# A change to a kernel

A Trainium2 kernel in raw Bass. Each change is traced through the code before it is run; then its result is given, and at the end why.

## The inputs

From the reference program:

~~~python
D_MODEL = 1024
BATCH = 1
SEQ = 256
DEPTH = 2
N_MIXERS = 2
D_FF = 2816
HG_HEADS = 8
HG_KEY = D_MODEL // HG_HEADS
HG_VAL = D_MODEL // HG_HEADS
HG_CHUNK = 64
FOX_HEADS = 16
FOX_HEAD_DIM = D_MODEL // FOX_HEADS
Q_BLOCK = 128
N_HG_LAYERS = (DEPTH + 1) // 2
N_FOX_LAYERS = DEPTH // 2
EPS = 1e-6
MASK_VALUE = -1e30
MIN_GATE = 1e-30
N_MEM = 256
N_MIXERS_2 = 3
HEAD_DIM = 64
MIX_HEADS = 12
MIX_WIDTH = MIX_HEADS * HEAD_DIM
XA_HEADS = 4
XA_WIDTH = XA_HEADS * HEAD_DIM
OUT_IN = MIX_WIDTH + XA_WIDTH
ROPE_THETA = 500000.0
ROT_DIM = HEAD_DIM // 4
LN_EPS = 1e-5
RMS_EPS = 1e-6
DEEPNORM_ALPHA = (2.0 * DEPTH) ** 0.25
DEEPNORM_BETA = (8.0 * DEPTH) ** -0.25
NSA_KV_HEADS = 4
NSA_GROUP = MIX_HEADS // NSA_KV_HEADS
NSA_KV_WIDTH = NSA_KV_HEADS * HEAD_DIM
CMP_LEN = 32
CMP_STRIDE = 16
CMP_HIDDEN = 128
SEL_BLOCK = 64
SEL_TOPK = 16
WINDOW = 512
NSA_QBLOCK = 32
NSA_IN = MIX_WIDTH + 6 * NSA_KV_WIDTH + 3 * MIX_HEADS + XA_WIDTH
MLA_Q_RANK = 256
MLA_KV_RANK = 128
def setup_inputs(seed=0):
    out = dict(first_inputs(seed))
    for name, value in second_inputs(seed + 1).items():
        if name != "x":
            out[name + "_2"] = value
    return out
def setup_inputs(seed=0):
    import zlib
    import numpy as np
    out = dict(_drawn_inputs(seed))
    spreads = {}
    factors = {'fox_q_norm_g': 6.041,
     'fox_k_norm_g': 5.54,
     'nsa_cmp_pe_2': 7.529,
     'mla_q_norm_2': 8.0,
     'mla_kv_norm_2': 8.0,
     'moe_b_grp_2': 8.0,
     'moe_b_exp_2': 8.0}
    for name, (base, spread) in spreads.items():
        noise = np.random.default_rng([zlib.crc32(name.encode()), seed]).standard_normal(out[name].shape)
        drawn = base * np.exp(spread * noise) if base else spread * noise
        out[name] = __import__('jax').numpy.asarray(drawn.astype(out[name].dtype))
    for name, factor in factors.items():
        out[name] = (out[name] * factor).astype(out[name].dtype)
    return out
~~~

## The kernel

This version passes the check below. Parts that the changes do not touch are left out, as marked.

~~~python
from contextlib import ExitStack
import numpy as np
import concourse.bass as bass
from concourse import mybir
F32 = mybir.dt.float32
F32R = mybir.dt.float32r
BF16 = mybir.dt.bfloat16
I32 = mybir.dt.int32
U32 = mybir.dt.uint32
ALU = mybir.AluOpType
ACT = mybir.ActivationFunctionType
X_AXIS = mybir.AxisListType.X
ds = bass.ds
P = 128
D = 1024
KD = D // P
T = 256
TT = T // P
FF = 2816
HG_H, HG_CHUNK = 8, 64
FOX_H, HD = 16, 64
NSA_H, NSA_KV, GROUP = 12, 4, 3
N_CMP, CMP_STRIDE, CMP_LEN = 15, 16, 32
XA_H = 4
MLA_H, MLA_K, MLA_NOPE, MLA_ROPE = 12, 96, 64, 32
# ... lines 26 to 34 left out
ARENA = 17408
NSA_ROT, NSA_THETA = 16, 500000.0
MLA_THETA = 10000.0
C_IDENT, C_ONES, C_EPS, C_LNEPS = 0, 128, 256, 257
C_ROTN, C_ROTM = 258, 386
C_CAUSAL = 514
C_CMPADD, C_CMPMUL = 898, 928
C_LEVEL = 958
C_RESET = C_LEVEL + 1024
C_INVN, C_INVM = C_RESET + 256, C_RESET + 257
# ... lines 45 to 51 left out
def constants():
# ... lines 53 to 56 left out
    for first, half, at in [(0, 8, C_ROTN), (64, 8, C_ROTN), (64, 16, C_ROTM)]:
# ... lines 58 to 66 left out
    for n in range(7):
        L = 1 << n
# ... lines 69 to 74 left out
    for first in (0, 64):
# ... lines 76 to 89 left out
    def inc(self, ins):
        ins.then_inc(self.sem, 1)
        self.n += 1
        return self.n
    def wait(self, eng, n=None):
        eng.wait_ge(self.sem, self.n if n is None else n)
# ... lines 96 to 101 left out
    def plan(self, dmas):
        n = len(self.targets)
        self.landed[n % SLOTS] += 16 * dmas
        self.targets.append(self.landed[n % SLOTS])
        return n
# ... lines 107 to 114 left out
        self.psum = psum
# ... lines 116 to 118 left out
    def plan(self, *names):
        for name in names:
            b = len(self.number) % 4
            self.own[b] += 1
            self.plan_by(name, self.ready[b], self.own[b])
# ... lines 124 to 128 left out
    def claim(self, pe, name):
        n = self.number[name]
        if n >= 4:
            pe.wait_ge(self.free[n % 4], n // 4)
        return self.at(name)
    def filled(self, ins, name):
        ins.then_inc(self.ready[self.number[name] % 4], 1)
    def wait(self, eng, name):
        eng.wait_ge(*self.done_at[name])
        return self.at(name)
    def read(self, ins, name):
        ins.then_inc(self.free[self.number[name] % 4], 1)
    def release(self, eng, name):
        eng.sem_inc(self.free[self.number[name] % 4], 1)
    def wait_read(self, eng, name):
        n = self.number[name]
        eng.wait_ge(self.free[n % 4], n // 4 + 1)
R_NORM, R_LB, R_HGN, R_LNG, R_LNB, R_FQ, R_FK, R_MQ, R_MKV, N_ROWS = 0, 48, 56, 57, 89, 121, 122, 123, 125, 126
class Core:
    def __init__(self, ctx, nc, a):
# ... lines 149 to 171 left out
        with ExitStack() as split:
            split.enter_context(nc.sbuf_tensor("before_units", [P, ARENA + 4 * KD * T], F32))
            self.more_units = split.enter_context(nc.sbuf_tensor("more_units", [P, 2, 2, 2 * T], F32))
        self.arena = f32("arena", [P, ARENA])
        self.wide = f32("wide", [P, 2, KD, T])
# ... lines 177 to 184 left out
        self.plan = f32("moe_plan", [1, 2], I32)
# ... lines 186 to 192 left out
        self.psum = ctx.enter_context(nc.psum_tensor("banks", [P, 8, 512], F32))
        self.acc = self.psum[:, 0:4, :].rearrange("p b (h t) -> p (b h) t", h=2)
        self.banks = Banks(ctx, nc, self.psum)
# ... lines 196 to 235 left out
        self.act_seq, self.dve_seq, self.pool_seq = Counted(s("act_seq")), Counted(s("dve_seq")), Counted(s("pool_seq"))
# ... lines 237 to 255 left out
    def keep_busy(self, pe, out, n, cols=512):
        for _ in range(n):
            pe.matmul(out[:, 0:cols], self.zeros[:, 0:P], self.zeros[:, 0:cols], start=True, stop=True, skip_group_check=True)
    def const(self, at, n, p=P):
        return self.c[0:p, at:at + n]
    @property
    def ident(self):
# ... lines 263 to 266 left out
class Start:
    def __init__(self, k):
        self.k = k
        self.fill = k.ring.plan(1)
        self.rows = k.cat.rearrange("p k t -> p (k t)")[:, 0:P]
        self.pe_rows = k.cat.rearrange("p k t -> p (k t)")[0:32, P:2 * P]
# ... lines 273 to 284 left out
        for at, n, src in [
            (R_NORM, 48, a["norm_g"].rearrange("l n (k p) -> (l n k) p", p=P)),
            (R_LB, 8, a["hg_lb_logits"].rearrange("l (k p) -> (l k) p", p=P)),
            (R_HGN, 1, a["hg_out_norm_g"]),
            (R_LNG, 32, a["ln_g_2"].rearrange("l n (k p) -> (l n k) p", p=P)),
            (R_LNB, 32, a["ln_b_2"].rearrange("l n (k p) -> (l n k) p", p=P)),
# ... lines 291 to 294 left out
        for half in (0, HD):
# ... lines 296 to 303 left out
        for dst, src in k.small_loads():
# ... lines 305 to 321 left out
    def dve(self, dve):
        k, b = self.k, self.k.banks
        for q in range(4):
            src = b.wait(dve, f"x{q}")
            ins = dve.tensor_copy(k.x[:, 2 * q:2 * q + 2, :].rearrange("p k t -> p (k t)"), src)
# ... lines 327 to 339 left out
        self.k, self.row, self.i, self.turn, self.first = k, row, k.norms, k.x_turns, k.xn_tiles
# ... lines 341 to 359 left out
        src = k.banks.wait(act, f"norm{self.i}")[:, 0:T]
# ... lines 361 to 372 left out
class Ffn:
# ... lines 374 to 377 left out
        self.j0, self.split, self.norm, self.turn = k.steps, k.splits, k.norms, k.x_turns
# ... lines 379 to 392 left out
        k, r, half = self.k, self.k.ring, self.body // 2
# ... lines 394 to 422 left out
        half = slice(part * KD * P, (part + 1) * KD * P)
# ... lines 424 to 509 left out
        k, at = self.k, (part * KD + kk) * P
# ... lines 511 to 613 left out
    def dve_input(self, dve):
        k = self.k
        for c in range(4):
            if not self.j0 and c == 2:
                self.dve_first_gate(dve)
            for kk in (2 * c, 2 * c + 1):
                dve.wait_ge(k.xs_hi, self.hi0 + kk + 1)
                ins = dve.scalar_tensor_tensor(out=k.x_lo[:, kk], in0=k.x[:, kk], scalar=self.gain(kk),
# ... lines 622 to 727 left out
class Mixer:
    block_fill = None
    following = None
    def plan_blocks(self, blocks, per_fill=3):
        self.block_fill = self.block_fill or {}
        for at in range(0, len(blocks), per_fill):
            some = blocks[at:at + per_fill]
            n = self.k.ring.plan(len(some))
            for i, (name, src) in enumerate(some):
                self.block_fill[name] = (n, i, src)
    def sp_blocks(self, eng, names=None):
        k, last = self.k, None
        for n, i, src in [self.block_fill[name] for name in names or self.block_fill]:
# ... lines 741 to 746 left out
    def block(self, name):
        n, i, src = self.block_fill[name]
        width = src.shape[1]
        return n, self.k.ring.slot(n)[:, i * 2048:i * 2048 + KD * width].rearrange("p (k n) -> p k n", k=KD)
# ... lines 751 to 754 left out
    def plan_pieces(self, fill, w, cols, per):
        k, made = self.k, []
        for kk in range(0, KD, per):
            made.append(k.n_pieces)
            self.piece_list.append((k.n_pieces, fill, w[:, kk:kk + per, cols]))
            k.n_pieces += 1
        return made
    def plan_columns(self, name, source, parts):
        fill, w = source
        self.jobs[name] = [(self.plan_pieces(fill, w, slice(at, at + n), 4), n, to) for at, n, to in parts]
        self.plan_done([name], name)
    def plan_rows(self, names, fill, w, width):
        self.jobs[names[0]] = (self.plan_pieces(fill, w, slice(0, width), min(KD, PIECE // width)), width)
        self.plan_done(names, names[0])
    def plan_done(self, banks, job):
        k = self.k
        for name in banks:
            k.banks.plan_by(name, k.piece_used, PIECES + k.n_pieces)
        self.job_end[job] = len(self.piece_list)
    def plan_split(self):
        self.piece_list, self.jobs, self.job_end, self.act_at, self.dve_at = [], {}, {}, 0, 0
# ... lines 776 to 787 left out
    def pe_tile(self, pe, out, made, n, x, split=None):
        for i, m in enumerate(made):
            per = KD // len(made)
            hi, lo = self.piece_parts(m, per, n)
            pe.wait_ge(self.k.piece_lo, m + 1)
            for j in range(per):
                kk = i * per + j
                if split is not None and kk % 2 == 0:
                    pe.wait_ge(self.k.xs_lo, 4 * split + kk // 2 + 1)
                last = self.pe_three(pe, out, (hi[:, j], lo[:, j]), (x[0][:, kk], x[1][:, kk]), kk == 0, kk == KD - 1)
            last.then_inc(self.k.piece_used, 1)
    def pe_columns(self, pe, name, split=None):
        k = self.k
        out = k.banks.claim(pe, name)
        for made, n, to in self.jobs[name]:
            self.pe_tile(pe, out[0:n, to:to + T], made, n, (k.half[1], k.half[0]), split)
    def pe_rows(self, pe, names):
        k = self.k
        made, width = self.jobs[names[0]]
        per = KD // len(made)
        banks = [k.banks.claim(pe, name) for name in names]
        outs = [banks[0][:, 0:width], banks[1][:, 0:width] if len(names) == 2 else banks[0][:, width:2 * width]]
        assert len(names) == 2 or len(made) == 1
        for i, m in enumerate(made):
            hi, lo = self.piece_parts(m, per, width)
            pe.wait_ge(k.piece_lo, m + 1)
            for t in range(TT):
                tok = slice(t * P, (t + 1) * P)
                for j in range(per):
                    kk = i * per + j
                    last = self.pe_three(pe, outs[t], (k.half[1][:, kk, tok], k.half[0][:, kk, tok]), (hi[:, j], lo[:, j]),
                                         kk == 0, kk == KD - 1)
            last.then_inc(k.piece_used, 1)
    def ahead(self, job):
        return min(self.job_end[job] + PIECES, self.in_pieces)
    def act_pieces(self, act, upto):
        k = self.k
        end = self.job_end[upto] if isinstance(upto, str) else upto
        while self.act_at < end:
            m, fill, raw = self.piece_list[self.act_at]
            if self.act_at == 0 or self.piece_list[self.act_at - 1][1] != fill:
                k.ring.wait_full(act, fill)
            act.wait_ge(k.piece_used, m + 1)
            act.activation(self.piece_parts(m, raw.shape[1], raw.shape[2])[0], raw, ACT.Copy).then_inc(k.piece_hi, 1)
            self.act_at += 1
    def dve_pieces(self, dve, upto):
        k = self.k
        end = self.job_end[upto] if isinstance(upto, str) else upto
        while self.dve_at < end:
            m, fill, raw = self.piece_list[self.dve_at]
# ... lines 838 to 879 left out
    def plan_out_pieces(self):
# ... lines 881 to 884 left out
        for n, half in self.out_order:
            fill = self.out_fills[n // 4]
# ... lines 887 to 896 left out
        for half, n in enumerate(self.out_fills):
# ... lines 898 to 903 left out
        for n, half in self.out_order:
# ... lines 905 to 916 left out
    def dve_out(self, dve, scale=1.0):
# ... lines 918 to 932 left out
class Hgrn2(Mixer):
    STEPS, PER_STEP = 16, 2
    def __init__(self, k, norm):
# ... lines 936 to 953 left out
        ar = k.arena
# ... lines 955 to 959 left out
        self.decay, at = [self.f], 5 * 2048
# ... lines 961 to 971 left out
        for half, n in enumerate(self.v_fills):
# ... lines 973 to 979 left out
    def step_banks(self, level, group):
        psum = self.k.psum
# ... lines 982 to 1024 left out
        for half in range(2):
# ... lines 1026 to 1090 left out
        src = b.wait(act, "hg_n")[0:HG_H, 0:T]
        b.read(act.activation(self.root, src, ACT.Sqrt, bias=k.const(C_EPS, 1, HG_H), scale=1.0 / P), "hg_n")
# ... lines 1093 to 1095 left out
    def dve_step(self, dve, i):
        k, seq = self.k, self.k.dve_seq
        level, group = i // 2 - 1, i % 2
        hs, ms = slice(4 * group, 4 * group + 4), slice(8 * group, 8 * group + 8)
        src = self.step_banks(level, group)
# ... lines 1101 to 1108 left out
        if level < 6:
# ... lines 1110 to 1112 left out
            keys, queries, ahead, behind = flat(self.kk, 0), flat(self.q, 1), decay(1), decay(0)
        else:
            keys, queries = self.kk[:, hs, 0:L], self.q[:, hs, T - L:T]
            ahead, behind = by[:, :, 0, 1:2].to_broadcast([P, 4, L]), by[:, :, 1, 0:1].to_broadcast([P, 4, L])
# ... lines 1117 to 1124 left out
        to = self.score[:, ms].rearrange("p m (b a l) -> p m b a l", a=2, l=L)[:, :, :, 1, :]
# ... lines 1126 to 1129 left out
        k, b, seq = self.k, self.k.banks, self.k.dve_seq
        dve.wait_ge(k.const_ready, 16)
        l, w, r = k.param[:, R_LB:R_LB + 8], k.lb_e[:], k.lb_r[:]
        for ins in (lambda: dve.tensor_tensor(w, l, l, ALU.subtract),
                    lambda: dve.tensor_scalar(w, w, 1.0, None, ALU.add),
                    lambda: dve.reciprocal(r, w),
                    lambda: dve.tensor_tensor(r, w, r, ALU.mult),
                    lambda: dve.tensor_tensor(k.lb[:], r, r, ALU.subtract),
                    lambda: dve.tensor_scalar(k.omlb[:], k.lb[:], -1.0, 1.0, ALU.mult, ALU.add)):
# ... lines 1139 to 1178 left out
class Attention(Mixer):
    TURN_LAG, COPY_LAG, VALUE_LAG, DEEP = 2, 3, 3, 4
# ... lines 1181 to 1195 left out
    def causal_unit(self, head, queries, keys, values, scale, gate=None, first=True, bias=None):
# ... lines 1197 to 1200 left out
        return dict(head=head, scores=scores, n=(P, T), masks=[k.const(C_CAUSAL + 256, P), k.const(C_CAUSAL + 128, T)], scale=scale,
                    gate=gate, values=values, spans=(T, P), blocks=((0, T), (1, 0), (1, P)), first=first)
    def full_unit(self, head, queries, keys, values, scale):
        k = self.k
        return dict(head=head, scores=[[(queries[:, t * P:(t + 1) * P], keys)] for t in range(TT)], n=(T, T),
                    masks=[k.const(C_CAUSAL, T)] * TT, scale=scale, gate=None, values=values, spans=(T, T),
                    blocks=((0, T), (1, 0), (0, T + P), (1, P)), first=True)
# ... lines 1208 to 1219 left out
    def pe_score(self, pe, i):
        k, pair = self.k, self.pairs[i]
        outs = [k.banks.claim(pe, f"{self.name}_s{i}_{half}") for half in range(2)]
        last = [None, None]
        for t, at, n in self.tiles(pair[0]):
# ... lines 1225 to 1229 left out
        for half in range(2):
# ... lines 1231 to 1236 left out
        for half in range(2):
# ... lines 1238 to 1244 left out
    def pe_value(self, pe, j):
        k, pair, g = self.k, self.pairs[j], self.u0 + j
# ... lines 1247 to 1253 left out
        at = 0
# ... lines 1255 to 1315 left out
    def dve_score(self, dve, i):
# ... lines 1317 to 1320 left out
        for half, u in enumerate(self.pairs[i]):
            name = f"{self.name}_s{i}_{half}"
            src = k.banks.wait(dve, name)
            for t, at, w in self.tiles(u):
                ins = dve.tensor_tensor_reduce(self.pr[i % self.DEEP][:, half, at:at + w], src[:, at:at + w], u["masks"][t], -u["scale"],
                                               -NEG_BIG, ALU.add, ALU.min, k.att_cols[:, 0, c, t, half:half + 1])
            k.banks.read(ins, name)
    def dve_weight(self, dve, j):
        k, seq, pair, g = self.k, self.k.dve_seq, self.pairs[j], self.u0 + j
# ... lines 1330 to 1339 left out
        for t, at, w in self.tiles(pair[0]):
            e = self.pr[j % self.DEEP][:, :, at:at + w]
            ins = dve.tensor_tensor(e, e, weight[:, t].unsqueeze(2).to_broadcast([P, 2, w]), ALU.mult)
# ... lines 1343 to 1347 left out
        src = k.psum[:, 2 + q % 2, :].rearrange("p (m t) -> p m t", m=2)
# ... lines 1349 to 1351 left out
class Fox(Attention):
    def __init__(self, k, norm):
        self.k, self.norm = k, norm
        a, ar, b = k.a, k.arena, k.banks
# ... lines 1356 to 1386 left out
        for h in range(FOX_H):
            pair, half = divmod(h, 2)
# ... lines 1389 to 1392 left out
    def sp(self, eng):
        k = self.k
        self.sp_blocks(eng)
        for half, n in enumerate(self.v_fills):
# ... lines 1397 to 1402 left out
        for half in range(2):
            for row, to, src in ((0, self.bq, self.c_hi), (1, self.bq, self.c_lo), (32, self.bk, self.n_hi), (33, self.bk, self.n_lo)):
                row += half * HD
                eng.dma_start(to[row:row + 1].bitcast(F32), src[half:FOX_H:2, :].bitcast(F32)).then_inc(self.bias_rows, 16)
# ... lines 1407 to 1436 left out
        for half in range(2):
# ... lines 1438 to 1444 left out
    def act(self, act):
        k, b = self.k, self.k.banks
        act.wait_ge(k.small_ready, k.small_all)
        act.activation(k.wz_split[:, 0], k.wz[:], ACT.Copy).then_inc(self.wz_ready, 1)
# ... lines 1449 to 1451 left out
        def root(kind):
            act.wait_ge(self.sq_used, 4 if kind == "k" else 8)
            act.activation(self.roots[kind], self.sums[kind], ACT.Sqrt, bias=k.const(C_EPS, 1, FOX_H), scale=1.0 / HD).then_inc(self.root_ready, 1)
        self.act_pieces(act, "fox_k0")
        for name in self.names:
# ... lines 1457 to 1476 left out
            if name == "fox_q1":
# ... lines 1478 to 1480 left out
                act.activation(self.ez, self.ez, ACT.Exp, scale=-1.0).then_inc(self.z_step, 1)
            if name == "fox_q2":
                act.wait_ge(self.z_step, 3)
                act.activation(self.ez, self.ez, ACT.Ln, bias=k.const(C_ONES, 1, FOX_H)).then_inc(self.z_step, 1)
        self.act_units(act)
        self.act_out(act)
    def dve(self, dve):
        k, b, seq = self.k, self.k.banks, self.k.dve_seq
# ... lines 1489 to 1492 left out
        def norm(kind):
            to, row = (self.kk, R_FK) if kind == "k" else (self.q, R_FQ)
# ... lines 1495 to 1501 left out
        def rroot(kind):
            dve.wait_ge(self.root_ready, 1 if kind == "k" else 2)
            dve.reciprocal(self.roots[kind], self.roots[kind]).then_inc(self.rroot_ready, 1)
        self.dve_pieces(dve, "fox_k0")
        src = b.wait(dve, "fox_z")[0:FOX_H, 0:T]
        dve.tensor_scalar(self.zb, src, k.bf[0:FOX_H, 0:1], None, ALU.add).then_inc(self.z_step, 1)
        dve.wait_ge(self.z_step, 1)
        b.release(dve, "fox_z")
        for name in self.names:
# ... lines 1511 to 1515 left out
            if name == "fox_q3":
# ... lines 1517 to 1521 left out
                dve.tensor_tensor_scan(self.cc, k.const(C_CAUSAL, T, FOX_H), self.ez, 0.0, ALU.add, ALU.add).then_inc(self.c_ready, 1)
# ... lines 1523 to 1534 left out
        k, seq = self.k, self.k.pool_seq
# ... lines 1536 to 1539 left out
        for half in range(2):
# ... lines 1541 to 1544 left out
class Rope:
# ... lines 1546 to 1550 left out
        self.angle, self.turns, self.half = (k.arena[:, n * 512:(n + 1) * 512].rearrange("p (r t) -> p r t", r=2) for n in range(3))
        self.reduced = k.s("rope_reduced")
    def act(self, act):
# ... lines 1554 to 1556 left out
        act.activation(self.half, self.angle, ACT.Sin, scale=0.5).then_inc(self.sined, 1)
    def dve(self, dve):
        k, seq = self.k, self.k.dve_seq
# ... lines 1560 to 1563 left out
        for r, col in ((0, C_INVN), (1, C_INVM)):
# ... lines 1565 to 1579 left out
        dve.tensor_scalar(k.rope[:, 0], self.half, -2.0, 1.0, ALU.mult, ALU.add).then_inc(k.rope_ready, 1)
class LayerNorm:
    def __init__(self, k, row, memory=None):
        self.k, self.row, self.i, self.memory = k, row, k.layer_norms, memory
        k.layer_norms += 1
        self.before = k.x_turns
# ... lines 1586 to 1615 left out
    def act(self, act):
# ... lines 1617 to 1623 left out
        src = b.wait(act, f"ln_v{i}")[:, 0:T]
# ... lines 1625 to 1628 left out
        for c in range(3):
            act.wait_ge(k.ln_scaled, 4 * i + c + 1)
            for kk in (2 * c, 2 * c + 1):
                g, bb = self.affine(kk)
                ins = act.activation(k.x[:, kk], k.xn[:, kk], ACT.Identity, scale=g, bias=bb)
            ins.then_inc(k.x_ready, 1)
    def affine(self, kk):
        return (self.k.param[:, at + self.row * KD + kk:at + self.row * KD + kk + 1] for at in (R_LNG, R_LNB))
    def dve(self, dve):
# ... lines 1638 to 1640 left out
        total = b.wait(dve, f"ln_m{i}")[:, 0:T].unsqueeze(1).to_broadcast([P, 2, T])
        for c in range(4):
            cs = slice(2 * c, 2 * c + 2)
            dve.scalar_tensor_tensor(out=k.xn[:, cs], in0=total, scalar=-1.0 / D, in1=k.x[:, cs],
                                     op0=ALU.mult, op1=ALU.add).then_inc(k.ln_centred, 1)
# ... lines 1646 to 1650 left out
        dve.reciprocal(k.rstd[:], k.std[:]).then_inc(k.ln_rstd, 1)
        dve.wait_ge(k.ln_rstd, i + 1)
        for c in range(4):
            cs = slice(2 * c, 2 * c + 2)
            dve.tensor_tensor(k.xn[:, cs], k.xn[:, cs], k.rstd[:].unsqueeze(1).to_broadcast([P, 2, T]), ALU.mult).then_inc(k.ln_scaled, 1)
        dve.wait_ge(k.ln_scaled, 4 * i + 4)
        for kk in (KD - 2, KD - 1):
            g, bb = self.affine(kk)
            dve.tensor_scalar(k.x[:, kk], k.xn[:, kk], g, bb, ALU.mult, ALU.add).then_inc(k.ln_last, 1)
# ... lines 1660 to 1663 left out
class MemoryRows:
# ... lines 1665 to 1667 left out
        self.xq, self.mk, self.mv, self.mem_t = (cut(a, n) for a, n in zip(at, (2, 2, 2, 8)))
        self.fill = k.ring.plan(2)
# ... lines 1670 to 1680 left out
    def pe_turned(self, pe):
        k, b, name = self.k, self.k.banks, self.name
        k.ring.wait_full(pe, self.fill)
# ... lines 1684 to 1710 left out
    def act_products(self, act):
        k, b, name = self.k, self.k.banks, self.name
        for part, to in (("mk", self.mk), ("mv", self.mv)):
            src = b.wait(act, f"{name}_{part}").rearrange("p (k t) -> p k t", k=2)
            b.read(act.activation(to, src, ACT.Copy), f"{name}_{part}")
        act.sem_inc(k.ring.free[self.fill % SLOTS], 1)
class Memory(Attention):
    def memory_units(self):
        m, units = self.memory, []
        for h in range(XA_H):
            pair, half = divmod(h, 2)
# ... lines 1722 to 1730 left out
    def dve_rotate(self, dve, name, raw, out, cos, sin, shape):
        k, b, seq = self.k, self.k.banks, self.k.dve_seq
        wide = lambda t: t.unsqueeze(1).to_broadcast(list(shape))
        rot = b.wait(dve, name + "_r")[raw.start_partition():raw.start_partition() + shape[0], 0:shape[1] * shape[2]]
        rot = rot.rearrange("p (m n) -> p m n", m=shape[1])
        seq.inc(dve.tensor_tensor(out, rot, wide(sin), ALU.mult))
        first = seq.n
        seq.inc(dve.tensor_tensor(raw, raw, wide(cos), ALU.mult))
        seq.wait(dve)
        b.read(dve.tensor_tensor(out, out, raw, ALU.add), name + "_r")
class Nsa(Memory):
    def __init__(self, k):
        self.k, self.rope = k, Rope(k)
        a, ar, b = k.a, k.arena, k.banks
        w = a["nsa_w_in_2"][0]
        offs = dict(q0=0, q1=256, q2=512, kc=768, vc=1024, ks=1280, vs=1536, kw=1792, vw=2048)
        col = lambda at, n=256: w[:, at:at + n]
        cut = lambda at, p, *s: ar[:p, at:at + int(np.prod(s))].rearrange(
            "p (a b) -> p a b", a=s[0])
        self.q, self.ks, self.kw = cut(0, P, 6, T), cut(1536, P, 4, T), cut(2560, P, 4, T)
        self.kc2, self.vc2 = cut(3584, P, NSA_KV + 1, T), cut(4864, P, NSA_KV + 1, T)
        self.vs, self.vw = cut(6144, P, 2, T), cut(8704, P, 2, T)
        self.kc, self.vc, self.ks_once, self.kw_once = (cut(10240 + n * 512, P, 2, T) for n in range(4))
# ... lines 1754 to 1759 stand in the diff
        self.gates, self.pe_bias = cut(8448, P, 2, 36), ar[:, 8520:8522]
        self.cmax, self.csum = cut(8528, P, TT, NSA_H), cut(8552, P, TT, NSA_H)
        heads = lambda at, p, n, m: ar[:p, at:at + n * m].rearrange("p (h n) -> p h n", h=n)
# ... lines 1763 to 1772 stand in the diff
        columns("kc")
        columns("vc")
        self.rotated = ["ks", "kw", "q0", "q1", "q2"]
        for i, n in enumerate(self.rotated):
            columns(n)
            if i:
                b.plan("nsa_" + self.rotated[i - 1] + "_r")
            if n == "kw":
                self.plan_rows(["nsa_vs0", "nsa_vs1"], *self.block("vs"), 256)
                self.plan_rows(["nsa_vw0", "nsa_vw1"], *self.block("vw"), 256)
# ... lines 1783 to 1798 stand in the diff
            for j, keys, v in ((1, self.ks, self.vs), (2, self.kw, self.vw)):
                for half in range(2):
                    h = 2 * pair + half
                    at, vcol = slice(half * HD, (half + 1) * HD), slice(h // GROUP * HD, (h // GROUP + 1) * HD)
                    units.append(self.causal_unit(h, self.q[at, pair], keys[at, h // GROUP], [v[:, m, vcol] for m in range(TT)], HD ** -0.5,
                                                  gate=self.gates[:, :, 6 * pair + j:6 * pair + j + 4:3], first=False))
        self.plan_units("nsa", units + self.memory_units(), ar[:, 10240:12288])
    def sp(self, eng):
        k = self.k
        self.memory.sp(eng)
# ... lines 1809 to 1820 left out
        for n, once, keys in (("ks", self.ks_once, self.ks), ("kw", self.kw_once, self.kw)):
            k.banks.wait_read(eng, f"nsa_{n}_r")
            for j in range(2):
                for half in range(2):
                    eng.dma_start(keys[half * HD:(half + 1) * HD, j:NSA_KV:2], once[j * HD:(j + 1) * HD]).then_inc(self.keys_placed, 16)
        self.sp_out(eng)
    def pe(self, pe):
# ... lines 1828 to 1844 left out
        def compressed():
# ... lines 1846 to 1853 left out
            pe.wait_ge(self.vc_spread, GROUP + 1)
            spread = self.hid_v.rearrange("p h n -> p (h n)")
            pe.matmul(out[:, 0:HD], spread[:, 0:P], k.cmp_w2[:, 1], start=True, stop=True)
            last = pe.matmul(out[0:HD, HD:2 * HD], spread[:, P:P + HD], k.cmp_w2[:, 1], start=True, stop=True)
            b.filled(last, "nsa_vcmp")
        for i, name in enumerate(self.rotated):
            self.pe_columns(pe, "nsa_" + name)
            if i:
                self.rotate(pe, i - 1)
            if name == "kw":
                self.pe_rows(pe, ["nsa_vs0", "nsa_vs1"])
                self.pe_rows(pe, ["nsa_vw0", "nsa_vw1"])
# ... lines 1866 to 1887 stand in the diff
        self.pe_out(pe)
    def pe_after_score(self, pe, step):
        k = self.k
        if step != 1:
            return
        pe.wait_ge(self.cmp_ready, 1)
        for t in range(TT):
            rows = self.pc[:, t].rearrange("p h n -> p (h n)")
            pe.transpose(k.psum[:, 2, t * P:(t + 1) * P], rows[:, 0:P], k.ident)
            last = pe.transpose(k.psum[0:HD, 2, T + t * P:T + (t + 1) * P], rows[:, P:P + HD], k.ident)
# ... lines 1898 to 1914 left out
    def act(self, act):
# ... lines 1916 to 1922 left out
        two = lambda t: t.rearrange("p (m t) -> p m t", m=2)
        for name, once in (("nsa_kc", self.kc), ("nsa_vc", self.vc)):
            self.act_pieces(act, self.ahead(name))
            b.read(act.activation(once, two(b.wait(act, name)), ACT.Copy), name)
        for i, name in enumerate(self.rotated):
            self.act_pieces(act, self.ahead("nsa_" + name))
            if i >= 3:
                b.wait_read(act, "nsa_" + self.rotated[i - 3] + "_r")
            b.read(act.activation(self.raw[i % 3], two(b.wait(act, "nsa_" + name)), ACT.Copy), "nsa_" + name)
            if name == "kw":
                for n, to in (("vs", self.vs), ("vw", self.vw)):
                    self.act_pieces(act, self.ahead(f"nsa_{n}0"))
                    for t in range(TT):
                        src = b.wait(act, f"nsa_{n}{t}")[:, 0:T]
                        b.read(act.activation(to[:, t], src, ACT.Copy), f"nsa_{n}{t}")
                for v, n in enumerate(("nsa_hk", "nsa_hv")):
                    act.wait_ge(self.pe_ready, v + 1)
                    src = b.at(n)[:, 0:4 * N_CMP].rearrange("p (h n) -> p h n", h=4)
                    act.activation(self.hid[v], src, ACT.Silu, bias=self.pe_bias[:, v:v + 1]).then_inc(self.hid_ready, 1)
                    act.wait_ge(self.hid_ready, v + 1)
                    b.release(act, n)
                self.release(act, self.w1_fill)
# ... lines 1945 to 1958 stand in the diff
        if step != 2:
            return
        k = self.k
        act.wait_ge(self.cmp_turned, 1)
        act.activation(self.pc_t[:, 0:T], k.psum[:, 2, 0:T], ACT.Copy).then_inc(self.cmp_turned, 1)
        act.activation(self.pc_t[0:HD, T:2 * T], k.psum[0:HD, 2, T:2 * T], ACT.Copy).then_inc(self.cmp_turned, 1)
    def dve(self, dve):
        k, b = self.k, self.k.banks
        self.rope.dve(dve)
# ... lines 1968 to 1975 stand in the diff
                self.dve_rotate(dve, "nsa_" + name, self.raw[i % 3], outs[i], cos, sin, (P, 2, T))
            if job == "vw0":
                for v, name in enumerate(("nsa_hk", "nsa_hv")):
# ... lines 1979 to 1986 stand in the diff
                    dve.tensor_tensor(to, src[0:p, at:at + HD].unsqueeze(1).to_broadcast([p, n, HD]),
# ... lines 1988 to 2014 stand in the diff
        dve.wait_ge(self.cmp_exped, 1)
        seq.inc(dve.tensor_tensor(pc, pc, mask(C_CMPMUL), ALU.mult))
        seq.wait(dve)
        seq.inc(dve.tensor_reduce(self.csum, pc, X_AXIS, ALU.add))
        seq.wait(dve)
# ... lines 2020 to 2026 stand in the diff
        dve.tensor_tensor(pc, pc, col(self.csum), ALU.mult).then_inc(self.cmp_ready, 1)
    def pool(self, pool):
        k = self.k
        pool.wait_ge(k.x_ready, 4 * self.turn)
        for v, to in enumerate((self.kc2, self.vc2)):
            pool.memset(to[:, NSA_KV], 0.0).then_inc(self.pe_cleared, 1)
# ... lines 2033 to 2038 stand in the diff
            pool.tensor_copy(self.hid_v.rearrange("p (h g) n -> p h g n", g=GROUP)[:, :, g, 0:N_CMP], self.hid[1]).then_inc(self.vc_spread, 1)
class Mla(Memory):
    def __init__(self, k, memory):
        self.k = k
        a, ar, b = k.a, k.arena, k.banks
        cut = lambda at, p, *s: ar[:p, at:at + int(np.prod(s))].rearrange("p (a b) -> p a b", a=s[0])
        self.q, self.kk, self.v = cut(0, P, MLA_H, T), cut(3072, P, MLA_H, T), cut(6144, P, TT, MLA_H * HD)
        self.cq, self.ckv = cut(7680, P, 2, T), ar[:, 8192:8192 + T]
        self.kr_raw, self.kr = cut(8448, MLA_K, 1, T), cut(8704, MLA_K, 1, T)
        self.raw = [cut(8960 + n * 512, MLA_K, 2, T) for n in range(3)]
        self.std = cut(10496, P, 2, T)
        self.memory = memory
# ... lines 2051 to 2084 left out
    def pe(self, pe):
# ... lines 2086 to 2094 left out
        rot = k.c[0:MLA_K, C_ROTM:C_ROTM + MLA_K]
# ... lines 2096 to 2128 left out
    def act(self, act):
# ... lines 2130 to 2133 left out
        src = b.wait(act, "mla_cq").rearrange("p (m t) -> p m t", m=2)
# ... lines 2135 to 2138 left out
        act.activation(self.kr_raw[:, 0], src[0:MLA_K, T:2 * T], ACT.Copy).then_inc(self.kr_copied, 1)
# ... lines 2140 to 2143 left out
        act.activation(self.std[:, 0], src[:, 0:T], ACT.Sqrt, bias=k.const(C_EPS, 1), scale=1.0 / 256).then_inc(self.std_ready, 1)
        act.activation(self.std[:, 1], src[:, T:2 * T], ACT.Sqrt, bias=k.const(C_EPS, 1), scale=1.0 / P).then_inc(self.std_ready, 1)
# ... lines 2146 to 2161 left out
    def dve(self, dve):
        k, b = self.k, self.k.banks
        cos, sin = k.rope[0:MLA_K, 0, 1, :], k.rope[0:MLA_K, 1, 1, :]
# ... lines 2165 to 2168 left out
        for out, src, row, std in ((self.cq[:, 0], cq[:, 0:T], R_MQ, 0), (self.cq[:, 1], cq[:, T:2 * T], R_MQ + 1, 0),
                                   (self.ckv, ckv[:, 0:T], R_MKV, 1)):
            if row != R_MQ + 1:
                dve.reciprocal(self.std[:, std], self.std[:, std]).then_inc(self.rstd_ready, 1)
# ... lines 2173 to 2185 left out
    def pool(self, pool):
        pool.wait_ge(self.kr_ready, 1)
        pool.tensor_copy(self.kk[HD:MLA_K], self.kr[HD:MLA_K].to_broadcast([MLA_ROPE, MLA_H, T])).then_inc(self.kr_placed, 1)
class Moe:
    GROUPS, SLOTS_N, STEPS, TURN = G_N, G_N + 1, 2 * E_G, 2 * E_G + 1
    def __init__(self, k, layer, norm):
# ... lines 2192 to 2206 left out
        sq, wide = flat(k.sq[:]), flat(k.wide[:, 1])
# ... lines 2208 to 2278 left out
    def pe(self, pe):
# ... lines 2280 to 2311 left out
        pe.wait_ge(sem["gates"], self.layer + 1)
# ... lines 2313 to 2329 left out
    def pe_gather(self, pe, slot, c):
        k, b = self.k, self.k.banks
        first = isinstance(slot, int)
# ... lines 2333 to 2533 left out
    def dve_route(self, dve):
# ... lines 2535 to 2543 left out
        top, total, top_e, two, both = self.cols[0:5]
        wide = lambda t: t.to_broadcast([P, TT, 4])
# ... lines 2546 to 2688 left out
def make_stages(k, stages):
    a = k.a
    made = []
# ... lines 2692 to 2718 left out
def build(nc, a, stages=99):
    with ExitStack() as ctx:
        k = Core(ctx, nc, a)
        start = Start(k)
        made = make_stages(k, stages)
        finish = Finish(k)
        block = ctx.enter_context(nc.Block())
# ... lines 2726 to 2774 left out
~~~

## The check

Each version is built for the chip and then run in the instruction-level simulator with its race detector on. The run must end, and the outputs must be finite and agree with the reference within bounds. A version can fail by a data race, a semaphore race, a deadlock, NaN or inf, wrong values, a read of memory that it has not written, or a refusal by the build. The simulator fills memory that was never written with NaN and refuses most reads of bytes that still belong to an earlier tile. The race detector takes semaphore waits and drains, with what follows from them, as order. Queue order serves between TensorE's matmuls and transposes, except in the row-tile case below; on another engine it does not order a compute instruction's write after an earlier compute instruction's read, whatever the distance. It also counts as data races, when nothing orders them, two engines on one PSUM bank and 32-partition quadrant, reads included; two matmuls from different row tiles of one tiling mode into one bank and quadrant; and two Pool instructions in which different Q7 cores both read or both write the same 16 partitions, the cores being counted from each operand's start partition. A wait on an engine's compute instruction covers its earlier compute instructions. Most reads of SBUF or PSUM bytes last written under another tensor's name are refused, padding included.

## Change 1, to the kernel above

~~~diff
--- before.py
+++ after.py
@@ -1754,6 +1754,8 @@
         self.raw = [cut(12544 + n * 512, P, 2, T) for n in range(3)]
         self.hid = [cut(14080 + n * 64, P, 4, N_CMP) for n in range(2)]
         self.kcmp, self.kcmp_raw = cut(14208, P, 4, N_CMP), cut(14272, P, 4, N_CMP)
+        self.kcmp_pairs = ar[:, 5824:5952].rearrange("p (h e n) -> p h e n", h=4, e=2)
+        self.gate_t = ar[0:36, 5568:5824]
         self.memory = MemoryRows(k, 0, "nsa", (6656, 7168, 7680, 8192))
         self.memory.plan_turned()
         self.memory.plan_products()
@@ -1763,10 +1765,10 @@
         self.vc_low, self.vc_high = heads(3584, P, 8, HD), heads(4096, HD, 4, HD)
         self.pc = ar[:, 4352:4864].rearrange("p (t h n) -> p t h n", t=TT, n=16)
         self.pc_t, self.hid_v = ar[:, 4864:5376], heads(5376, P, NSA_H, 16)
-        self.first, self.then = ("kc", "vc", "ks", "kw", "vs", "vw"), ("q0", "q1", "q2", "xq", "gt")
+        self.first, self.then = ("kc", "vc", "ks", "kw", "vs", "vw"), ("q0", "q1", "q2", "gt", "xq")
         self.plan_blocks([(n, col(offs[n])) for n in self.first])
         self.w1_fill = k.ring.plan(1)
-        self.plan_blocks([(n, col(offs[n])) for n in self.then[:3]] + [("xq", col(2340)), ("gt", col(2304, 36))])
+        self.plan_blocks([(n, col(offs[n])) for n in self.then[:3]] + [("gt", col(2304, 36)), ("xq", col(2340))])
         self.plan_out("nsa", a["w_out_2"][0])
         self.plan_split()
         columns = lambda n: self.plan_columns("nsa_" + n, self.block(n), [(0, P, 0), (P, P, T)])
@@ -1783,16 +1785,19 @@
                 b.plan("nsa_hk", "nsa_hv")
             if n == "q1":
                 b.plan("nsa_kcmp", "nsa_vcmp")
+        fill, w = self.block("gt")
+        self.jobs["nsa_gt"] = [(self.plan_pieces(fill, w, slice(0, 36), KD), 36, 0)]
+        self.plan_done(["nsa_gt"], "nsa_gt")
         b.plan("nsa_kcmp_r", "nsa_q2_r")
         columns("xq")
-        b.plan("nsa_cs0", "nsa_cs1")
-        self.plan_rows(["nsa_gt"], *self.block("gt"), 36)
+        b.plan("nsa_gt_r", "nsa_cs")
         self.plan_out_pieces()
         s = lambda n: k.s("nsa_" + n)
         self.cat_ready, self.pe_ready, self.hid_ready = s("cat"), s("pe"), s("hid")
         self.pe_placed, self.pe_cleared = s("pe_placed"), s("pe_cleared")
         self.pairs_placed, self.keys_placed = s("pairs_placed"), s("keys_placed")
         self.vc_spread, self.vc_ready = s("vc_spread"), s("vc_ready")
+        self.kcmp_low = s("kcmp_low")
         self.cmp_shifted, self.cmp_exped, self.cmp_ready, self.cmp_turned = s("cmp_shifted"), s("cmp_exped"), s("cmp_ready"), s("cmp_turned")
         units = []
         for pair in range(NSA_H // 2):
@@ -1866,22 +1871,32 @@
                 hidden()
             if name == "q1":
                 compressed()
-        k.keep_busy(pe, k.psum[:, 0, :], 16)
+        self.pe_columns(pe, "nsa_gt")
         self.pe_rotate(pe, "nsa_kcmp", flat(self.kcmp_raw), k.const(C_ROTN, P), (P, 4 * N_CMP))
         self.rotate(pe, len(self.rotated) - 1)
-        self.pe_columns(pe, "nsa_xq")
+        xq, split = b.claim(pe, "nsa_xq"), (k.half[1], k.half[0])
+        made, n, to = self.jobs["nsa_xq"][0]
+        self.pe_tile(pe, xq[0:n, to:to + T], made, n, split)
+        b.wait_read(pe, "nsa_gt")
+        out = b.claim(pe, "nsa_gt_r")
+        for t in range(TT):
+            last = pe.transpose(out[:, t * 36:(t + 1) * 36], self.gate_t[:, t * P:(t + 1) * P], k.ident[0:36, 0:36])
+        b.filled(last, "nsa_gt_r")
+        pe.wait_ge(self.kcmp_low, 1)
         b.wait_read(pe, "nsa_kcmp_r")
         b.wait_read(pe, "nsa_q2_r")
-        for half in range(2):
-            out, at = b.claim(pe, f"nsa_cs{half}"), slice(half * HD, (half + 1) * HD)
-            for t in range(TT):
-                for pair in range(NSA_H // 2):
-                    col = (t * NSA_H // 2 + pair) * 16
-                    last = pe.matmul(out[:, col:col + N_CMP], self.q[at, pair, t * P:(t + 1) * P], self.kcmp[at, (2 * pair + half) // GROUP],
-                                     start=True, stop=True)
-            b.filled(last, f"nsa_cs{half}")
-        self.pe_rows(pe, ["nsa_gt"])
-        b.wait_read(pe, "nsa_gt")
+        out = b.claim(pe, "nsa_cs")
+        for t in range(TT):
+            for pair in range(NSA_H // 2):
+                col = (t * NSA_H // 2 + pair) * 32
+                low, high = (2 * ((2 * pair + half) // GROUP) + half for half in range(2))
+                keys = self.kcmp_pairs.rearrange("p h e n -> p (h e) n")[:, low:high + 1:high - low]
+                last = pe.matmul(out[:, col:col + 32].rearrange("p (e n) -> p e n", e=2), self.q[:, pair, t * P:(t + 1) * P], keys,
+                                 start=True, stop=True)
+        b.filled(last, "nsa_cs")
+        made, n, to = self.jobs["nsa_xq"][1]
+        self.pe_tile(pe, xq[0:n, to:to + T], made, n, split)
+        b.wait_read(pe, "nsa_xq")
         pe.wait_ge(self.vc_ready, 2)
         pe.wait_ge(self.keys_placed, 128)
         self.pe_units(pe)
@@ -1945,14 +1960,15 @@
             if name == "q1":
                 src = b.wait(act, "nsa_kcmp")[:, 0:4 * N_CMP].rearrange("p (h n) -> p h n", h=4)
                 b.read(act.activation(self.kcmp_raw, src, ACT.Copy), "nsa_kcmp")
-        self.act_pieces(act, self.ahead("nsa_xq"))
-        b.read(act.activation(self.memory.xq, two(b.wait(act, "nsa_xq")), ACT.Copy), "nsa_xq")
-        self.act_pieces(act, "nsa_gt")
-        src = two(b.wait(act, "nsa_gt")[:, 0:72])
-        b.read(act.activation(self.gates, src, ACT.Sigmoid), "nsa_gt")
+        self.act_pieces(act, self.ahead("nsa_gt"))
+        b.read(act.activation(self.gate_t, b.wait(act, "nsa_gt")[0:36, 0:T], ACT.Copy), "nsa_gt")
+        self.act_pieces(act, "nsa_xq")
+        src = two(b.wait(act, "nsa_gt_r")[:, 0:72])
+        b.read(act.activation(self.gates, src, ACT.Exp, scale=-1.0), "nsa_gt_r")
         act.wait_ge(self.cmp_shifted, 1)
         pc = self.pc[:, :, 0:NSA_H, 0:N_CMP]
         act.activation(pc, pc, ACT.Exp).then_inc(self.cmp_exped, 1)
+        b.read(act.activation(self.memory.xq, two(b.wait(act, "nsa_xq")), ACT.Copy), "nsa_xq")
         self.act_units(act)
         self.act_out(act)
     def act_before(self, act, step):
@@ -1968,8 +1984,8 @@
         self.dve_input(dve, k.x)
         cos, sin = k.rope[:, 0, 0, :], k.rope[:, 1, 0, :]
         outs = [self.ks_once, self.kw_once] + [self.q[:, 2 * n:2 * n + 2] for n in range(3)]
-        after = dict(zip(("kw", "q0", "q1", "q2", "xq"), enumerate(self.rotated)))
-        for job in ("kc", "vc", "ks", "kw", "vs0", "vw0", "q0", "q1", "q2", "xq", "gt"):
+        after = dict(zip(("kw", "q0", "q1", "q2", "gt"), enumerate(self.rotated)))
+        for job in ("kc", "vc", "ks", "kw", "vs0", "vw0", "q0", "q1", "q2", "gt", "xq"):
             self.dve_pieces(dve, self.ahead("nsa_" + job))
             if job in after:
                 i, name = after[job]
@@ -1979,8 +1995,6 @@
                     src = b.wait(dve, name)
                     dve.tensor_copy(self.pe_bias[:, v:v + 1], src[:, 4 * N_CMP:4 * N_CMP + 1]).then_inc(self.pe_ready, 1)
             if job == "q2":
-                ends = slice(CMP_LEN - 1, T, CMP_STRIDE)
-                self.dve_rotate(dve, "nsa_kcmp", self.kcmp_raw, self.kcmp, cos[:, ends], sin[:, ends], (P, 4, N_CMP))
                 src = b.wait(dve, "nsa_vcmp")
                 for at, p, to in ((0, P, self.vc_low), (HD, HD, self.vc_high)):
                     n = to.shape[1]
@@ -1988,27 +2002,41 @@
                                       k.const(C_ROWHEAD, n, p).unsqueeze(2).to_broadcast([p, n, HD]), ALU.mult).then_inc(self.vc_ready, 1)
                 dve.wait_ge(self.vc_ready, 2)
                 b.release(dve, "nsa_vcmp")
+                self.dve_keys(dve, cos, sin)
         self.dve_compressed(dve)
         self.dve_units(dve)
         self.dve_out(dve, ALPHA)
+    def dve_keys(self, dve, cos, sin):
+        b, seq, ends = self.k.banks, self.k.dve_seq, slice(CMP_LEN - 1, T, CMP_STRIDE)
+        wide = lambda t: t[:, ends].unsqueeze(1).to_broadcast([P, 4, N_CMP])
+        rot = b.wait(dve, "nsa_kcmp_r")[:, 0:4 * N_CMP].rearrange("p (m n) -> p m n", m=4)
+        seq.inc(dve.tensor_tensor(self.kcmp, rot, wide(sin), ALU.mult))
+        seq.inc(dve.tensor_tensor(self.kcmp_raw, self.kcmp_raw, wide(cos), ALU.mult))
+        seq.wait(dve)
+        dve.wait_ge(self.pe_cleared, 3)
+        put = lambda at, half: dve.tensor_tensor(self.kcmp_pairs[at, :, half, 0:N_CMP], self.kcmp[at], self.kcmp_raw[at], ALU.add)
+        put(slice(0, HD), 0).then_inc(self.kcmp_low, 1)
+        b.read(put(slice(HD, P), 1), "nsa_kcmp_r")
     def dve_compressed(self, dve):
         k, b, seq = self.k, self.k.banks, self.k.dve_seq
         pc, shape = self.pc[:, :, 0:NSA_H, 0:N_CMP], [P, TT, NSA_H, N_CMP]
         mask = lambda at: k.const(at, TT * N_CMP).rearrange("p (t n) -> p t n", t=TT).unsqueeze(2).to_broadcast(shape)
         col = lambda c: c.unsqueeze(3).to_broadcast(shape)
         seq.inc(dve.memset(self.pc, 0.0))
+        b.wait_read(dve, "nsa_gt_r")
+        seq.inc(dve.tensor_scalar(self.gates, self.gates, 1.0, 3.0e38, ALU.add, ALU.min))
         seq.wait(dve)
-        for half in range(2):
-            src = b.wait(dve, f"nsa_cs{half}")[:, 0:TT * NSA_H * 8].rearrange("p (t h n) -> p t h n", t=TT, n=16)[:, :, :, 0:N_CMP]
-            for t in range(TT):
-                add = k.const(C_CMPADD + t * N_CMP, N_CMP).unsqueeze(1).to_broadcast([P, NSA_H // 2, N_CMP])
-                ins = dve.scalar_tensor_tensor(out=self.pc[:, t, half:NSA_H:2, 0:N_CMP], in0=src[:, t], scalar=HD ** -0.5, in1=add,
-                                               op0=ALU.mult, op1=ALU.add)
-                if t == 0:
-                    seq.inc(ins)
-            b.read(ins, f"nsa_cs{half}")
+        seq.inc(dve.reciprocal(self.gates, self.gates))
+        src = b.wait(dve, "nsa_cs")[:, 0:TT * NSA_H * 16].rearrange("p (t h n) -> p t h n", t=TT, n=16)[:, :, :, 0:N_CMP]
+        for t in range(TT):
+            add = k.const(C_CMPADD + t * N_CMP, N_CMP).unsqueeze(1).to_broadcast([P, NSA_H, N_CMP])
+            ins = dve.scalar_tensor_tensor(out=self.pc[:, t, 0:NSA_H, 0:N_CMP], in0=src[:, t], scalar=HD ** -0.5, in1=add,
+                                           op0=ALU.mult, op1=ALU.add)
+            if t == 0:
+                seq.inc(ins)
+        b.read(ins, "nsa_cs")
         seq.wait(dve)
-        b.wait_read(dve, "nsa_cs1")
+        b.wait_read(dve, "nsa_cs")
         seq.inc(dve.tensor_reduce(self.cmax, pc, X_AXIS, ALU.max))
         seq.wait(dve)
         dve.tensor_tensor(pc, pc, col(self.cmax), ALU.subtract).then_inc(self.cmp_shifted, 1)
@@ -2020,7 +2048,6 @@
         seq.inc(dve.tensor_scalar(self.csum, self.csum, 1e-30, None, ALU.max))
         seq.wait(dve)
         seq.inc(dve.reciprocal(self.csum, self.csum))
-        b.wait_read(dve, "nsa_gt")
         seq.wait(dve)
         seq.inc(dve.tensor_tensor(self.csum, self.csum, self.gates[:, :, 0:3 * NSA_H:3], ALU.mult))
         seq.wait(dve)
@@ -2033,6 +2060,7 @@
             pool.wait_ge(self.pe_cleared, v + 1)
             pool.tensor_copy(to[:, NSA_KV, 0:32:2], k.pe_cols[:, v * 16:(v + 1) * 16]).then_inc(self.pe_placed, 1)
         pool.wait_ge(self.hid_ready, 2)
+        pool.memset(self.kcmp_pairs, 0.0).then_inc(self.pe_cleared, 1)
         pool.memset(self.hid_v, 0.0).then_inc(self.vc_spread, 1)
         pool.wait_ge(self.vc_spread, 1)
         for g in range(GROUP):
~~~

### Trace

1. Hunks in order.
   - Arena: adds `kcmp_pairs` (columns 5824..5952, [P,4,2,16]) and `gate_t` (36 partitions, 5568..5824).
   - Blocks: order is now gt, then xq, in one ring fill.
   - Plan: gt becomes a column job of one piece, width 36. Bank order becomes gt, kcmp_r, q2_r, xq, gt_r, cs. `kcmp_low` is new.
   - PE: `keep_busy` goes. gt is projected transposed, xq is split into two tiles around gt_r and cs, and cs uses one bank.
   - ACT: copies gt to `gate_t`, takes exp(-g) from gt_r, and evacuates xq after the compressed Exp.
   - DVE: adds `dve_keys`, a hand-made sigmoid and a 12-head cs read, and moves the gate wait.
   - Pool: one more memset, a third `pe_cleared` increment.

2. Arena overlap. `vc2` is `cut(4864, P, 5, T)`, covering 4864..6144. `hid_v` covers 5376..5568 (12*16), `pc_t` 4864..5376, and `vs` starts at 6144. The new views are disjoint from these last three and from each other, but lie on old `vc2` bytes. Could PE still be reading `vc2`? The Pool memset follows `pool.wait_ge(self.hid_ready, 2)`. ACT increments that after `pe_ready` 2, which DVE raises after `b.wait(dve, "nsa_hv")`. The matmuls that filled hv are therefore finished. ACT's write of `gate_t` comes later on ACT, after its own `pe_ready` wait. The interior of `hidden()` is left out, so its waits for placed data are not visible. That those writes precede its reads is a requirement the diff does not alter.

3. Bank numbering. Call kcmp a, then vcmp a+1, q2 a+2, q1_r a+3, gt a+4, kcmp_r a+5, q2_r a+6, xq a+7, gt_r a+8, cs a+9, s0_0 a+10, s0_1 a+11. PE claims in that same order. gt waits for kcmp's read (ACT, q1 trip). kcmp_r waits for vcmp's release, which DVE does just before `dve_keys`. xq waits for q1_r's read, done in DVE's q2 trip. gt_r waits for gt's read, cs for kcmp_r's, and s0_1 for xq's. Every awaited read is issued without needing the claimer.

4. Pieces. gt is one piece of 8*36 = 288 elements; the old `assert len(names) == 2 or len(made) == 1` already required one. xq has 4 pieces x0..x3, two per tile. Does PE at gt have its piece before DVE blocks in `dve_keys`? DVE first runs `dve_pieces(self.ahead("nsa_q2"))`, reaching job_end + PIECES, so gt is included whenever PIECES is at least 1. ACT's q2 trip does likewise. ACT's last xq piece before gt_r is x3, needing the piece PIECES back to be used. PE finishes x0 and x1 in tile 0 before waiting on ACT for anything that follows x3. With PIECES at 2 or more this moves. The constant's line is left out, but `made` holds two pieces per tile and `ahead` prefetches a whole window. Nothing printed makes it 1.

5. Wait cycle, followed through. PE tile 0, then `b.wait_read(pe, "nsa_gt")`: ACT reads gt before its xq pieces. PE fills gt_r, then waits for `kcmp_low`, kcmp_r and q2_r. DVE does `dve_keys` in the q2 trip and rotates q2 in the gt trip (`after` maps gt to q2), both independent of xq. PE fills cs. DVE needs gt_r read by ACT, which is available, then cs, and raises `cmp_shifted`. ACT takes Exp, then waits for xq. PE runs tile 1 straight after cs, with no ACT evacuation between. The cycle is open.

6. xq bank. Its done value is `PIECES + k.n_pieces` after all four pieces, so ACT cannot pass after tile 0. Between tiles other banks are written. Tile 1 may clear the written bits of the bank (the Trainium skill's PSUM page: bits, not data), and tile 0's columns are already complete. `k.half` was formerly read after the compressed scores too, by `pe_rows(["nsa_gt"])`, so tile 1 does not extend that buffer's life past a printed writer.

7. `dve_keys`. `kcmp` = rot*sin and `kcmp_raw` *= cos go through `seq`, then `seq.wait`. `b.wait` on kcmp_r orders the in-place write after PE's read of `kcmp_raw`. `dve.wait_ge(self.pe_cleared, 3)` orders the puts after the memset, and 3 is reachable only by the third Pool memset. `ends` is 31..255 step 16, 15 values, matching N_CMP. Both inputs of the second put start at partition 64, the same quadrant. The read increment sits on the second put. PE waits for `kcmp_low` and that read, so both halves have landed. Padding column 15 and the opposite halves are zero from the memset.

8. Key slices. Pair 0: low 0, high 1, step 1. Pair 1: heads 2 and 3, groups 0 and 1, low 0, high 3, slice 0:4:3 gives 0 and 3. Pair 4: groups 2 and 3, low 4, high 7, slice 4:8:3. Pair 5: 6, 7. Entry e=0 is nonzero only on partitions 0..63, so the 128-row contraction yields head 2*pair; e=1 yields 2*pair+1. Output columns: (t*6+pair)*32, last 352..384, within 512. The DVE view indexes (t*12+h)*16, which equals that column plus e*16. Row tiles at partition 64 are gone, so no cross-row-tile question arises.

9. Gate transpose. `gate_t[:, 0:128]` is [36,128], identity [36,36], output [128,36]; both t fill 0..72. ACT's `two` view gives [P,2,36], the former layout. All 36 rows and 256 columns are written by ACT first. The projection puts 36 output partitions, with M=36 stationary columns, in one bank. Two fp32 transposes at disjoint columns share the bank with no accumulation.

10. Gate arithmetic. exp(-g)+1 clamped to 3e38, then the reciprocal, is the sigmoid. Could exp overflow? That needs g below about -88. `b.wait_read(dve, "nsa_gt_r")` precedes the first DVE access, `seq.wait` separates the reciprocal, and the later `seq.wait` covers it before `csum` uses gates. The removed gt wait on DVE is replaced by this one.

11. cs read. The t=0 instruction increments `seq`. The t=1 one increments the bank's free count, waited by `b.wait_read(dve, "nsa_cs")` before the reduce. The memset of `pc` is awaited before the writes.

12. Semaphores. On the gt bank's free count the order is kcmp, gt, gt_r, each gated by the next claim, and the next increment is s1_0, read by DVE itself. PE's waits for kcmp_r, q2_r and xq each precede the fill whose read raises the count again. No wait can be met by a stray increment.

13. Removed waits. PE no longer ends on gt's read but on xq's, a later ACT instruction, so it covers more. `keep_busy` on bank 0 carried no wait. Pool's `hid_v` memset and `kcmp_pairs` memset touch disjoint columns and start at the same partition.

14. Weighing. No printed line leads to a fault. The riskiest access is the PE read of `kcmp_pairs` on reused `vc2` bytes. It is closed by `pool.wait_ge(self.hid_ready, 2)`, `dve.wait_ge(self.pe_cleared, 3)` and `b.wait_read(pe, "nsa_kcmp_r")`. The remaining doubt is in left-out helpers and the window size PIECES. The forecast is that the version passes.

Verdict before the run: it passes the check (chance of passing: 86 in 100).

### Result

The version passed the check. It also gave the right result on a Trainium2 chip.

## Why change 1 passed

A near version failed with a data race:

~~~text
RaceCondition: Single-core race (core 0)
WRITE(arena) without proper synchronization with prior op WRITE(arena) which is Activation instruction #614, but this WRITE is only synchronized with Activation instructions through #613.
Prior Instruction I-2128 : ACT Activation wait:S[bank_ready_3]>=10 out=[dt.float32@arena_set+8192:[[17408, 128], [1, 512]]] in=[dt.float32@banks_set+3584:[[4096, 128], [1, 512]], 0, 1, 0] func=ActivationFunctionType.Copy  update:S[bank_free_3]++1
Current Instruction I-7262 :  PL Memset out=[dt.float32@arena_set+8576:[[17408, 128], [1, 128]]] mode=Const constant=0  update:S[nsa_pe_cleared]++1
~~~

From that version to this one:

~~~diff
--- before.py
+++ after.py
@@ -1755,5 +1755,5 @@
         self.hid = [cut(14080 + n * 64, P, 4, N_CMP) for n in range(2)]
         self.kcmp, self.kcmp_raw = cut(14208, P, 4, N_CMP), cut(14272, P, 4, N_CMP)
-        self.kcmp_pairs = ar[:, 8576:8704].rearrange("p (h e n) -> p h e n", h=4, e=2)
+        self.kcmp_pairs = ar[:, 5824:5952].rearrange("p (h e n) -> p h e n", h=4, e=2)
         self.gate_t = ar[0:36, 5568:5824]
         self.memory = MemoryRows(k, 0, "nsa", (6656, 7168, 7680, 8192))
@@ -2060,6 +2060,6 @@
             pool.wait_ge(self.pe_cleared, v + 1)
             pool.tensor_copy(to[:, NSA_KV, 0:32:2], k.pe_cols[:, v * 16:(v + 1) * 16]).then_inc(self.pe_placed, 1)
+        pool.wait_ge(self.hid_ready, 2)
         pool.memset(self.kcmp_pairs, 0.0).then_inc(self.pe_cleared, 1)
-        pool.wait_ge(self.hid_ready, 2)
         pool.memset(self.hid_v, 0.0).then_inc(self.vc_spread, 1)
         pool.wait_ge(self.vc_spread, 1)
~~~

The riskiest new access is Pool's `pool.memset(self.kcmp_pairs, 0.0)`, because the view has no arena space of its own. Here it is columns 5824..5952. These lie in old `vc2` (4864..6144), and 5888..5952 also lies in the `to[:, NSA_KV]` slot that Pool filled earlier.

The line above it, `pool.wait_ge(self.hid_ready, 2)`, keeps it right. ACT makes the second increment only after `pe_ready` 2, and DVE raises that after `b.wait(dve, "nsa_hv")`, so the matmuls that filled hv have finished. `dve.wait_ge(self.pe_cleared, 3)` then holds DVE's writes behind the memset.

The near version put the view at 8576..8704 and cleared it before that wait. `MemoryRows(k, 0, "nsa", (6656, 7168, 7680, 8192))` places the eight-row `mem_t` at 8192..10240. The message shows ACT writing 8192..8704 and the Pool memset writing 128 columns from 8576, so all 128 overlap. Pool was synchronized only through ACT #613, one short of the writer #614.

The rule is the checker's, as the message applies it: overlapping writes on two engines need a wait that covers the earlier one. Which edit alone would suffice is not run.

The trace in hindsight. The forecast was right. Step 2 decided it, with step 7: the reused `vc2` columns, Pool's wait on `hid_ready`, and DVE's wait for `pe_cleared` 3. Step 5 has one false clause, that ACT reads gt before its xq pieces: `self.act_pieces(act, self.ahead("nsa_gt"))` stands before that read and goes up to PIECES pieces past gt's, so into xq's. The conclusion holds, because those pieces wait for no piece later than gt's, which PE uses before it waits for gt's read. Recounted: `hid_v` ends at 5568, the third `pe_cleared` increment is the new memset, the bank order a to a+11 matches the plan, and the last score columns are 352..384. Step 2 rested on the left-out inside of `hidden()`, and step 4 on the unprinted value of `PIECES`; the pass settles both for the simulator, and the separate chip run gave the right result. Step 2 compared the views with `vc2`, `hid_v`, `pc_t` and `vs`, and did not mention `mem_t`, where the near version broke.

To carry over. When a change places a new view on reused arena columns, list every earlier tenant of those columns with its last writer and reader, and check that the first write to the view, a clearing memset included, stands after a wait that covers them.
